# A change to a kernel

A Trainium2 kernel in raw Bass. Each change is traced through the code before it is run; then its result is given, and at the end why.

## The inputs

From the reference program:

~~~python
D_MODEL = 1024
BATCH = 1
SEQ = 1024
DEPTH = 1
DEC_BATCH = 8
DEC_SEQ = 1
PAST_LEN = 8192
PAGE_SIZE = 128
EPS = 1e-6
D_S5 = D_MODEL // 2
S5_GROUP_CH = 16
S5_GROUPS = D_S5 // S5_GROUP_CH
S5_STATE = 64
D_LRU = D_MODEL // 2
LRU_HEADS = 8
LRU_BW = D_LRU // LRU_HEADS
CONV_W = 4
LRU_C = 8.0
PEER_HEADS = 8
PEER_DQ = 256
PEER_DK = PEER_DQ // 2
N_KEYS = 128
N_EXPERTS = N_KEYS * N_KEYS
PEER_TOPK = 16
PEER_BLOCK = 128
D_IN = D_S5 + 2 * D_LRU + 2 * D_MODEL
SPLITS = (D_S5, D_S5 + D_LRU, D_S5 + 2 * D_LRU, D_S5 + 2 * D_LRU + D_MODEL)
kernel_name = "hybrid_s5_rglru_peer_step"
~~~

The reference program's inputs, by name, type and shape:

~~~text
x_prompt: float32 [1, 1024, 1024]
x_sample: float32 [8, 1, 1024]
state_s5_re: float32 [1, 8, 32, 64]
state_s5_im: float32 [1, 8, 32, 64]
state_lru_h: float32 [1, 8, 512]
state_conv: float32 [1, 8, 3, 512]
w_in: float32 [1, 1024, 3584]
s5_lam_re: float32 [1, 32, 64]
s5_lam_im: float32 [1, 32, 64]
s5_log_dt: float32 [1, 32]
s5_b_re: float32 [1, 32, 64, 16]
s5_b_im: float32 [1, 32, 64, 16]
s5_c_re: float32 [1, 32, 16, 64]
s5_c_im: float32 [1, 32, 16, 64]
s5_d: float32 [1, 512]
s5_w_glu: float32 [1, 512, 512]
s5_b_glu: float32 [1, 512]
conv_w: float32 [1, 4, 512]
conv_b: float32 [1, 512]
lru_w_a: float32 [1, 8, 64, 64]
lru_b_a: float32 [1, 8, 64]
lru_w_x: float32 [1, 8, 64, 64]
lru_b_x: float32 [1, 8, 64]
lru_lam: float32 [1, 8, 64]
w_proj_a: float32 [1, 512, 1024]
w_proj_b: float32 [1, 512, 1024]
w_out: float32 [1, 1024, 1024]
norm_mix: float32 [1, 1024]
norm_ffn: float32 [1, 1024]
peer_w_q: float32 [1, 1024, 2048]
peer_keys: float32 [1, 8, 2, 128, 128]
peer_u: float32 [1, 16384, 1024]
peer_v: float32 [1, 16384, 1024]
norm_final: float32 [1024]
~~~

## The kernel

This version passes the check below. Parts that the changes do not touch are left out, as marked.

~~~python
from contextlib import ExitStack
import numpy as np
import concourse.bass as bass
from concourse import mybir
F32 = mybir.dt.float32
U32 = mybir.dt.uint32
I32 = mybir.dt.int32
ALU = mybir.AluOpType
ACT = mybir.ActivationFunctionType
AX = mybir.AxisListType.X
P = 128
D = 1024
KT = D // P
SEQ = 1024
NS = 8
# ... lines 16 to 18 left out
CH = SEQ // C
N = C + NS
# ... lines 21 to 23 left out
QT = DB // P
SJ = 16
CONV = 4
HEADS = 8
TOPK = 16
NKEY = 128
# ... lines 30 to 35 left out
PAIR = 2
BT = HEADS * TOPK // PAIR
# ... lines 38 to 42 left out
SLOT = 2 * HEADS * TOPK
# ... lines 44 to 56 left out
AT_GATE, AT_GLU, AT_MIX, AT_OUT, AT_X2, AT_TR, AT_PROJ, AT_Q = 20, 51, 53, 62, 71, 74, 75, 81
SECOND_AT = 10
TRUNK_W = [("w_in", m) for m in range(28)] + [("w_glu", m) for m in range(4)]
# ... lines 60 to 70 stand in the diff
    kept = RESIDENT if c else HOMES
    return HOMES.index(weight(c, l)) if weight(c, l) in kept else None
RINGED = [[l for l in range(SLOTS if c else SLOTS0) if home(c, l) is None] for c in range(CH)]
def pair_of(c, l):
    name, m = weight(c, l)
    both = [k for k in RINGED[c] if weight(c, k) in ((name, m - m % 2), (name, m - m % 2 + 1)) and abs(k - l) < 2]
    return tuple(both)
PAIRS = [list(dict.fromkeys(pair_of(c, l) for l in RINGED[c])) for c in range(CH)]
def ring_at(c, l):
    return sum(len(PAIRS[k]) for k in range(c)) + PAIRS[c].index(pair_of(c, l))
# ... lines 81 to 86 left out
def at_s5_in(jp):
    return max(at_scan(PIECES * jp) - 2, 2)
# ... lines 89 to 121 left out
def own(c):
    return OWN if c else OWN0
def end(c):
    return OLD + own(c)
def final_at(c):
    return own(c) + 55 * (BC - own(c)) // OLD if c < CH - 1 else BT + 4
# ... lines 128 to 169 left out
def steps_at(c, t):
    old = BC - own(c - 1) if c else OLD
    return t * old // OLD if t <= OLD else old + t - OLD
def spread(batches, c):
    if c:
        yield from batches(c - 1, own(c - 1), BC, None)
    yield from batches(c, 0, own(c), c - 1 if c else None)
def paced(batches, c):
    steps, done = spread(batches, c), [0 if c else OLD]
    def upto(t):
        while done[0] < steps_at(c, t):
            next(steps)
            done[0] += 1
    return upto
class Arena:
    def __init__(self, tensor, at=0):
        self.tensor, self.at = tensor, at
    def take(self, *dims, dt=F32):
        n = int(np.prod(dims))
        v = self.tensor[:, self.at:self.at + n]
        self.at += n
        if dt != F32:
            v = v.bitcast(dt)
        if len(dims) == 2:
            v = v.rearrange("p (a b) -> p a b", a=dims[0])
        elif len(dims) == 3:
            v = v.rearrange("p (a b c) -> p a b c", a=dims[0], b=dims[1])
        return v
def build(nc, i_, o_):
    with ExitStack() as ctx:
        ARENA = 56784
        arena = ctx.enter_context(nc.sbuf_tensor("arena", [P, ARENA], F32))
        psum = ctx.enter_context(nc.psum_tensor("psum", [P, 8, 512], F32))
        hn_dram = nc.dram_tensor("hn_scratch", (NS, D), F32, kind="Internal").ap()
        s8_dram = nc.dram_tensor("s8_scratch", (NS, HEADS, 2 * NKEY), F32, kind="Internal").ap()
        def sem(name):
            return ctx.enter_context(nc.semaphore(name))
        T = Arena(arena)
# ... lines 208 to 219 left out
        hT_all = T.take(KT * N)
# ... lines 221 to 235 left out
        x_tok = Arena(arena, tok_at).take(2, D)
        assert tok_at + 2 * D <= T.at
        hn1 = yS.rearrange("p a b -> p (a b)")[:, 0:D]
        hns = rT.rearrange("p a b -> p (a b)")[:, 0:D]
# ... lines 240 to 246 left out
        ident = T.take(P)
# ... lines 248 to 252 left out
        nffnT, nfinT = T.take(KT), T.take(KT)
# ... lines 254 to 271 left out
        S = Arena(arena, s5_at)
# ... lines 273 to 288 left out
        bp = [W.take(2, SJ, 32) for _ in range(2)]
# ... lines 290 to 292 left out
        ident32 = W.take(32)
        HJ = SJ // 2
        big, big2 = W.take(HJ, SEG), W.take(HJ, SEG)
# ... lines 296 to 307 stand in the diff
        idxn = R.take(2 * HEADS, TOPK, dt=U32)
        gn = R.take(2 * HEADS, TOPK)
        dots_ = R.take(DOTS, PAIR)
        ac = R.take(DOTS, PAIR)
        wt = R.take(DOTS, PAIR)
        ss2, rt2 = R.take(1), R.take(1)
        uDiag = Arena(arena, R.at).take(QT, 4 * NS)
        i8 = R.take(TOPK)
        g8 = R.take(TOPK)
        iS = R.take(HEADS, dt=U32)
        gS, accS, acS, wS = (R.take(HEADS) for _ in range(4))
        w8 = R.take(HEADS, NS)
        mk, mk2 = R.take(NS), R.take(NS)
        qT0 = ga[:, 0:2, 0:P]
        kb0 = xc.rearrange("p a b -> p (a b)")[:, QT * N - 4 * NKEY:QT * N].rearrange("p (h s n) -> p h s n", h=2, s=2)
        sS = xc.rearrange("p a b -> p (a b)")[:, 0:4 * NKEY].rearrange("p (a b) -> p a b", a=4)
        nfs = hT_all[:, 0:D]
        ss = R.take(3)
        iota = R.take(16)
        assert R.at <= ARENA, R.at
        K = Arena(arena, s5_at)
        sM = K.take(4, NKEY)
        oh = K.take(4, 256)
# ... lines 331 to 358 left out
        home_in = [sem(f"home_in{k}") for k in range(len(HOMES))]
# ... lines 360 to 363 left out
        unit = sem("unit")
        evac = sem("evac")
# ... lines 366 to 369 left out
        bu_read = sem("bu_read")
# ... lines 371 to 379 left out
        hn_ok = sem("hn_ok")
        hns_out = sem("hns_out")
        tr_ok, tr_ev = sem("tr_ok"), sem("tr_ev")
# ... lines 383 to 391 left out
        uv_in = [sem(f"uv_in{k}") for k in range(UV)]
        u_used = sem("u_used")
        v_pe = sem("v_pe")
# ... lines 395 to 400 stand in the diff
        yo_ok = sem("yo_ok")
        y_out = [sem(f"y_out{k}") for k in range(2)]
        i8_ok, turn_mm, turn_ok = sem("i8_ok"), sem("turn_mm"), sem("turn_ok")
        hnS_in, nfs_in = sem("hnS_in"), sem("nfs_in")
# ... lines 405 to 408 left out
        PB = [psum[:, 0, :], psum[:, 1, :]]
        SB = [psum[:, 2, :], psum[:, 3, :]]
        YB = [psum[:, 4, :], psum[:, 5, :]]
# ... lines 412 to 414 left out
        PV = psum[:, 6:8, :]
        PVf = PV.rearrange("p a b -> p (a b)")
        PBf, SBf = [psum[:, k:k + 2, :].rearrange("p a b -> p (a b)") for k in (0, 2)]
        PS = psum[:, 4:6, :]
# ... lines 419 to 427 stand in the diff
        def halves(v):
            return v.rearrange("p (r n) -> p r n", r=2)
        def parities(v):
# ... lines 431 to 435 left out
        def _(sp):
            for half, landed in ((0, x0_in), (1, x_in)):
                cols = slice(KT // 2 * C * half, KT // 2 * C * half + KT // 2 * C)
                sp.dma_start(hT_all[:, cols], i_["xT"][:, cols]).then_inc(landed, 16)
            def load_weights(c, l):
                name, m = weight(c, l)
                w = i_[name][m // 2]
# ... lines 443 to 449 left out
                elif c == 0 and WEIGHTS0.index((name, m)) == l:
                    sp.dma_start(homes[k], w[:, m % 2]).then_inc(home_in[k], 16)
# ... lines 452 to 456 left out
            for g2 in range(2):
                sp.dma_start(ldt[64 * g2:64 * g2 + 64, :], i_["log_dt"][g2].partition_broadcast(64)).then_inc(step_in, 16)
            for name, dst in (("lam_re", lre), ("lam_im", lim), ("prm", prm), ("nmix", nmix)):
                sp.dma_start(dst, i_[name]).then_inc(step_in, 16)
            for l in range(2 * RING):
                load_weights(0, l)
            for name, dst in (("b_raw", braw), ("c_raw", craw), ("s5_0", s0), ("sconv", sconv), ("slru", slru),
                              ("convw3", convw3), ("nffnT", nffnT), ("nfinT", nfinT)):
                sp.dma_start(dst, i_[name]).then_inc(par_in, 16)
            sp.dma_start(bd, i_["lru_bd"]).then_inc(bd_in, 16)
            def load_x(c, last):
# ... lines 468 to 470 left out
                sp.dma_start(acc[0], i_["x_tok"][c * C:c * C + P, :]).then_inc(tok_in, 16)
                sp.dma_start(x_tok[:, 0], i_["x_tok"][c * C + P:c * C + 2 * P, :]).then_inc(tok_in, 16)
                if last:
                    sp.dma_start(x_tok[0:NS, 1], i_["x_tok"][SEQ:TOK, :]).then_inc(tok_in, 16)
            def next_columns(c):
                at, n = KT * C * (c + 1), KT * columns(c + 1)
                sp.wait_ge(x2_ok, 4 * (c + 1))
                sp.dma_start(hT_all[:, 0:n], i_["xT"][:, at:at + n]).then_inc(x_in, 16)
            def keys(pair, scores):
                need(sp, s_mm, scores)
                at = 4 * (pair % QT)
                sp.dma_start(kb[:, pair % 2], i_["keys"][:, at:at + 4, :]).then_inc(key_in[pair % 2], 16)
            def first_chunk():
                for l in range(2 * RING, SLOTS0):
# ... lines 485 to 494 left out
                    if l == 47:
                        load_x(0, False)
                        sp.dma_start(kb0, i_["keys"][:, 0:4, :]).then_inc(key0_in, 16)
            def chunk(c, last):
                for l in range(SLOTS):
                    if l == 52:
                        if last:
                            sp.wait_ge(x2_ok, 4 * (c + 1) + 2)
                            sp.dma_start(nfs, i_["norm_final"].partition_broadcast(P)).then_inc(nfs_in, 16)
                            sp.wait_ge(hn_ok, 2 * CH + 1)
                            sp.dma_start(hn_dram, hns[0:NS]).then_inc(hns_out, 16)
# ... lines 506 to 524 left out
            sp.dma_start(o_["conv_p"], halo).then_inc(st_out, 16)
            sp.dma_start(o_["conv_s"][:, :, 0:2, :], sconv[:, :, 1:3, :]).then_inc(st_out, 16)
            sp.dma_start(o_["conv_s"][:, :, 2, :], hsmp).then_inc(st_out, 16)
# ... lines 528 to 534 stand in the diff
            for t in range(2):
                sp.wait_ge(y_out[t], 16 * (CH + t))
            sp.wait_ge(st_out, 16 * 7)
        @block.gpsimd
        def _(pool):
            pool.memset(ident, 0.0).then_inc(cz, 1)
# ... lines 541 to 543 left out
            pool.affine_select(out=ident, in_=ident, compare_op=ALU.not_equal, fill=1.0, base=0,
# ... lines 545 to 592 left out
        def _(act):
            def af(out, in_, f, **kw):
                return nc.scalar.activation(out, in_, f, **kw)
# ... lines 596 to 604 left out
            def weigh(c, b):
                r = b % DOTS
                act.wait_ge(u_used, SLOT * c + PAIR * (b + 1))
# ... lines 608 to 620 left out
            def weigh_last():
                c, b, i = CH - 1, BC - 1, SLOT - PAIR
                r = b % DOTS
                act.wait_ge(u_used, SLOT * c + i + 1)
                af(ac[:, r, 0:1], dots_[:, r, 0:1], ACT.Gelu_apprx_tanh)
                act.drain()
                af(wt[:, r, 0:1], ac[:, r, 0:1], ACT.Copy, scale=flat(gn)[:, i:i + 1])
                act.drain()
                act.wait_ge(v_pe, pe_slots(c, i - PAIR))
                af(dg[:, PAIR * (b % 2)], ident2, ACT.Copy, scale=wt[:, r, 0:1]).then_inc(dg_ok, 1)
                act.wait_ge(u_used, SLOT * c + i + 2)
                af(ac[:, r, 1:2], dots_[:, r, 1:2], ACT.Gelu_apprx_tanh)
                act.drain()
                af(wt[:, r, 1:2], ac[:, r, 1:2], ACT.Copy, scale=flat(gn)[:, i + 1:i + 2]).then_inc(w_ok, 1)
                af(rt2, ones[:, 0:1], ACT.Sqrt)
            def batches(c, lo, hi, prev):
# ... lines 637 to 643 stand in the diff
                    elif stage == 2:
                        act.wait_ge(fm_ok, 2 * fc + t + 1)
                        af(rt2, ss2, ACT.Sqrt).then_inc(fr_ok, 1)
                    elif stage == 4 and (fc, t) == (CH - 1, 1):
                        rows = o_["y_prompt"][fc * C + t * P:fc * C + t * P + P, :]
                        for half in range(2):
                            cols = slice(512 * half, 512 * half + 512)
                            act.wait_ge(yo_ok, 2 * CH + half)
                            act.dma_start(rows[:, cols], acc[t][:, cols]).then_inc(y_out[t], 16)
                    elif stage == 4:
                        act.wait_ge(yo_ok, 2 * fc + t + 1)
                        act.dma_start(o_["y_prompt"][fc * C + t * P:fc * C + t * P + P, :], acc[t]).then_inc(y_out[t], 16)
                    if s == SECOND_AT:
# ... lines 657 to 664 stand in the diff
                        weigh(c, s)
                    yield
            def sample():
                act.wait_ge(turn_ok, 1)
                for h in range(0, HEADS, PAIR):
# ... lines 670 to 672 left out
                    for k in range(PAIR):
                        af(wS[:, h + k:h + k + 1], acS[:, h + k:h + k + 1], ACT.Copy, scale=gS[:, h + k:h + k + 1])
                    act.drain()
                    for k in range(PAIR):
                        af(w8[:, h + k], mk2, ACT.Copy, scale=wS[:, h + k:h + k + 1]).then_inc(w8_ok, 1)
            def sample_squares():
                act.wait_ge(adds_ok, 1)
                af(PSf[0:NS], x_tok[0:NS, 1], ACT.Square, accum_out=ss[0:NS, 0:1]).then_inc(sums_ok, 1)
            def sample_root():
                act.wait_ge(fms_ok, 1)
                af(ss[0:NS, 1:2], ss[0:NS, 0:1], ACT.Sqrt).then_inc(frs_ok, 1)
# ... lines 684 to 701 left out
            def first_lists(upto):
                def query(u, h, s, dst):
                    act.wait_ge(unit, u + 1)
                    af(dst, PB[s][:, 0:dst.shape[1]], ACT.Copy).then_inc(evac, 1)
                def scores(n, lists_, src):
# ... lines 707 to 716 left out
                    act.sem_inc(s_ev, 1)
                def root(n, t):
# ... lines 719 to 721 left out
                    act.sem_inc(rt2_ok, 1)
                def columns_of(n, t, banks):
                    act.wait_ge(tr_ok, n + 1)
                    af(gb[:, :, P * t:P * t + P], banks.rearrange("p a (k b) -> p (a k) b", b=P), ACT.Copy)
                    act.drain()
                    act.sem_inc(tr_ev, 1)
                def glu(q, n, cols):
                    act.wait_ge(glu_mm, n + 1)
                    af(rT[:, q, cols], GLUB[q][:, 0:P], ACT.Tanh, scale=0.5, bias=bglu[:, q:q + 1]).then_inc(glu_ev, 1)
# ... lines 731 to 736 left out
                act.sem_inc(tr_ev, 1)
                square_sum(0, 0, P, uvring[:, 0, 0:D])
                act.sem_inc(sq2_ok, 1)
# ... lines 740 to 754 left out
                act.sem_inc(sq2_ok, 1)
# ... lines 756 to 782 left out
            def chunk(c, last):
# ... lines 784 to 801 left out
                if last:
                    act.drain()
                    for r in range(4):
                        rows = slice(32 * r, 32 * r + 32)
                        af(uDiag[rows, :, NS * r:NS * r + NS], uS[rows, :, C:N], ACT.Copy).then_inc(smp_in, 1)
                act.wait_ge(halo_ok, c + 1)
                af(xl[:, :, 0:CONV - 1], halo, ACT.Copy)
                for q in range(QT):
                    upto(at_in(U_XL + q) + 1)
                    act.wait_ge(unit, units(c) + U_XL + q + 1)
                    af(xl[:, q, CONV - 1:CONV - 1 + n], PB[q % 2][:, 0:n], ACT.Copy).then_inc(evac, 1)
                for q in range(QT):
# ... lines 814 to 818 left out
                    if first and q == 1:
# ... lines 820 to 824 left out
                        af(flat(kT[:, 0:QT]), PV[:, 0, 0:P], ACT.Copy).then_inc(kt_ok, 1)
# ... lines 826 to 831 left out
                def mixing_gate(m):
                    u = ga_unit(c, m)
                    act.wait_ge(unit, units(c) + u + 1)
                    dst = (ga if m < KT else gb)[:, m % KT, 0:n]
                    if m == KT:
                        act.wait_ge(halo_ok, c + 2)
                    af(dst, PB[u % 2][:, 0:n], ACT.Tanh, scale=0.5).then_inc(evac, 1)
# ... lines 839 to 877 left out
                for q in range(QT):
                    act.wait_ge(unit, units(c) + U_GLU + q + 1)
                    af(rT[:, q, 0:n], PB[q % 2][:, 0:n], ACT.Tanh, scale=0.5, bias=bglu[:, q:q + 1]).then_inc(evac, 1)
# ... lines 881 to 883 left out
                act.sem_inc(sq2_ok, 1)
# ... lines 885 to 890 left out
                act.sem_inc(rt2_ok, 1)
                upto(AT_TR)
                act.wait_ge(tr_ok, c + 2)
# ... lines 894 to 898 left out
                act.sem_inc(tr_ev, 1)
                for h in range(HEADS):
                    for s in range(2):
# ... lines 902 to 907 left out
                        af(qT[:, s, 0:n], PB[s][:, 0:n], ACT.Copy).then_inc(evac, 1)
# ... lines 909 to 919 left out
                    act.sem_inc(s_ev, 1)
# ... lines 921 to 928 left out
            act.sem_inc(sum_ok, 1)
# ... lines 930 to 935 left out
            for k in range(KT):
                af(raw[:, k], hT[0][:, k], ACT.Copy, scale=nmix[:, k:k + 1]).then_inc(raw_in, 1)
            norm_root(0, C)
            for q in range(2):
                act.wait_ge(raw_ok, q + 1)
                act.sem_inc(evac, 1)
# ... lines 942 to 957 left out
        def _(dve):
# ... lines 959 to 965 left out
            def stt(out, a, s1, b, op0=ALU.mult, op1=ALU.add):
                return V.scalar_tensor_tensor(out=out, in0=a, scalar=s1, in1=b, op0=op0, op1=op1)
# ... lines 968 to 972 left out
            def settled(ins):
                dve.wait_ge(dve_done, marked(ins))
# ... lines 975 to 978 left out
            def norm_mean(c, n):
                dve.wait_ge(ss_ok, c + 1)
                ts(rstd[:, 0:n], SB[0][:, 0:n], 1.0 / D, EPS).then_inc(ms_ok, 1)
# ... lines 982 to 984 left out
            def norm_scale(c, n, ks):
                for k in ks:
                    stt(hT[c][:, k, 0:n], hT[c][:, k, 0:n], nmix[:, k:k + 1], rstd[:, 0:n], ALU.mult, ALU.mult).then_inc(hT_ok, 1)
# ... lines 988 to 1028 left out
            dve.sem_inc(set_a, 1)
# ... lines 1030 to 1054 left out
            dve.sem_inc(set_a, 1)
# ... lines 1056 to 1113 left out
            dve.sem_inc(bp_ok, 1)
# ... lines 1115 to 1134 left out
            def c_tables():
# ... lines 1136 to 1146 left out
                dve.sem_inc(s5_ok, 1)
# ... lines 1148 to 1179 left out
            def s5(c, jp):
# ... lines 1181 to 1188 left out
                dve.wait_ge(bu_ok, SJ // 2 * c + jp + 1)
                tt(by4[0], bu, cos4, ALU.mult)
                tt(by4[1], bu, sin4, ALU.mult).then_inc(bu_read, 1)
                dve.wait_ge(bu_read, SJ // 2 * c + jp + 1)
# ... lines 1193 to 1217 left out
                if jp >= 2:
                    dve.wait_ge(y_mm, SJ // 2 * c + jp - 1)
# ... lines 1220 to 1244 left out
            def topk(n, rows, tiles, weights, experts):
# ... lines 1246 to 1284 left out
                tt(esh[0:rows, 0:tiles], CT, CT[:, :, 0:1].to_broadcast([rows, tiles, 16]), ALU.subtract).then_inc(cs_ok, 1)
# ... lines 1286 to 1305 left out
            def first_topk(between):
# ... lines 1307 to 1353 left out
                tt(esh[:, 0], CT, CT[:, 0:1].to_broadcast([P, 16]), ALU.subtract).then_inc(cs_ok, 1)
                dve.drain()
                dve.sem_inc(best_ok, 1)
# ... lines 1357 to 1373 left out
                dve.sem_inc(idx_ok, 1)
# ... lines 1375 to 1378 left out
            def add_sums(c, t):
                dve.drain()
                dve.wait_ge(v_pe, pe_slots(c, SLOT // 2 * (t + 1)))
                tt(acc[t][:, 0:512], PV[:, 0], acc[t][:, 0:512], ALU.add)
                for r, o in zip((0, HP), TURNED[1]):
                    v = acc[t][r:r + HP, 512:D]
# ... lines 1385 to 1389 left out
            def mean_square(c, t):
                dve.wait_ge(sum_ok, 2 * c + t + 2)
                ts(ss2, ss2, 1.0 / D, EPS).then_inc(fm_ok, 1)
            def scale_y(c, t):
                dve.wait_ge(fr_ok, 2 * c + t + 1)
# ... lines 1395 to 1401 stand in the diff
                for cols in [slice(0, D)] if (c, t) != (CH - 1, 1) else [slice(0, 512), slice(512, D)]:
                    stt(acc[t][:, cols], acc[t][:, cols], rt2[:, 0:1], weights[:, cols], ALU.mult, ALU.mult).then_inc(yo_ok, 1)
            def dots(c, b):
                for k in range(PAIR):
                    i = PAIR * b + k
# ... lines 1407 to 1414 stand in the diff
                    t = i // (SLOT // 2)
                    dve.drain()
                    dve.wait_ge(w_ok, dve_slots(c, i) + 1)
                    stt(acc[t], uvring[:, place(c, i) % UV, D:2 * D], wt[:, b % DOTS, PAIR - 1:PAIR], acc[t]).then_inc(v_dve, 1)
            def batches(c, lo, hi, prev):
                for s in range(lo, hi):
                    fc, t, stage = final_stage(c, s, prev)
                    if stage == 1:
                        add_sums(fc, t)
                    elif stage == 2:
                        mean_square(fc, t)
# ... lines 1426 to 1432 stand in the diff
                        row(c, s - 1)
                    elif s == 0 and prev is not None:
                        row(prev, BC - 1)
                    yield
            def spread_lists():
                rows = slice(0, NS * HEADS)
                blocks = ident[rows, 0:NS * HEADS]
# ... lines 1440 to 1442 left out
                for dst, src in ((spread_i, i8), (spread_g, g8)):
                    tt(dst[rows], src[rows].unsqueeze(1).to_broadcast([NS * HEADS, NS, TOPK]),
                       sample_of[rows].unsqueeze(2).to_broadcast([NS * HEADS, NS, TOPK]), ALU.mult)
                dve.drain()
                dve.sem_inc(i8_ok, 1)
            def turned_lists():
# ... lines 1449 to 1452 left out
                dve.sem_inc(turn_ok, 1)
            def sample():
                dve.wait_ge(hnS_in, 16 * NS)
                for h in range(HEADS):
# ... lines 1457 to 1463 stand in the diff
                tt(x_tok[0:NS, 1], PSf[0:NS], x_tok[0:NS, 1], ALU.add).then_inc(adds_ok, 1)
            def sample_mean():
                dve.wait_ge(sums_ok, 1)
                ts(ss[0:NS, 0:1], ss[0:NS, 0:1], 1.0 / D, EPS).then_inc(fms_ok, 1)
            def sample_scale():
                dve.wait_ge(frs_ok, 1)
                V.reciprocal(ss[0:NS, 1:2], ss[0:NS, 1:2])
                dve.drain()
                dve.wait_ge(nfs_in, 16)
                stt(x_tok[0:NS, 1], x_tok[0:NS, 1], ss[0:NS, 1:2], nfs[0:NS], ALU.mult, ALU.mult).then_inc(yos_ok, 1)
            def mix(c, m, u, cols, bank):
                dve.wait_ge(unit, u + 1)
                A, B2 = ga[:, m, cols], gb[:, m, cols]
                n = cols.stop - cols.start
                stt(A, A, 1.0, bank[0][:, 0:n], ALU.add, ALU.mult)
                settled(stt(B2, B2, 1.0, bank[1][:, 0:n], ALU.add, ALU.mult))
                stt(hT[c][:, m, cols], A, 0.5, B2, ALU.mult, ALU.add).then_inc(mix_ok, 1)
            def residual_half(t, rn, banks, half):
                v = x2_at[t][0:rn, 512 * half:512 * half + 512]
                stt(v, banks[half][0:rn], 0.5, v, ALU.mult, ALU.add).then_inc(x2_ok, 1)
            def residual(t, rn, banks):
# ... lines 1485 to 1491 left out
                for half in range(2):
                    residual_half(t, rn, banks, half)
            def first_lists(upto):
                def mean(n, t):
                    dve.wait_ge(sq2_ok, n + 1)
                    ts(ss[:, t:t + 1], ss[:, t:t + 1], 1.0 / D, EPS)
                    dve.drain()
                    dve.sem_inc(ms2_ok, 1)
                def root_inverse(n, t):
                    dve.wait_ge(rt2_ok, n + 1)
                    V.reciprocal(ss[:, t:t + 1], ss[:, t:t + 1])
                    dve.drain()
                    dve.sem_inc(root_ok, 1)
                def scale(n, t):
                    dve.wait_ge(nf_ok, n + 1)
                    stt(hn_at[t], x2_at[t], ss[:, t:t + 1], PBf, ALU.mult, ALU.mult).then_inc(hn_ok, 1)
                def gated(q, n, cols, done):
                    dve.wait_ge(glu_ev, n + 1)
                    stt(uS[:, q, cols], rT[:, q, cols], 1.0, yS[:, q, cols], ALU.add, ALU.mult).then_inc(done, 1)
                early, late = slice(0, P), slice(P, C)
                for q in range(QT):
# ... lines 1513 to 1520 left out
                dve.wait_ge(tr_ok, 1)
                for k in range(KT // 2, KT):
                    ts(gb[:, k, 0:P], x2T[:, P * k:P * k + P], nffnT[:, k:k + 1])
                dve.drain()
                dve.sem_inc(cols_ok, 1)
# ... lines 1526 to 1545 left out
                dve.sem_inc(idx_ok, 1)
# ... lines 1547 to 1552 left out
                for h in range(2, HEADS + 1):
# ... lines 1554 to 1569 left out
                    dve.sem_inc(idx_ok, 1)
                upto(end(0))
            def chunk(c, last):
# ... lines 1573 to 1604 left out
                for q in range(QT):
                    dve.wait_ge(evac, evacs(c) + U_GLU + q + 1)
                    stt(uS[:, q, 0:n], rT[:, q, 0:n], 1.0, yS[:, q, 0:n], ALU.add, ALU.mult).then_inc(a_ok, 1)
# ... lines 1608 to 1613 left out
                for t, rn, r0 in rows_of(last):
                    residual(t, rn, OUTB[t])
                upto(AT_X2 + 1)
                dve.wait_ge(sq2_ok, c + 2)
                for t, rn, r0 in rows_of(last):
                    ts(ss[0:rn, t:t + 1], ss[0:rn, t:t + 1], 1.0 / D, EPS)
                dve.drain()
                dve.sem_inc(ms2_ok, 1)
                upto(AT_X2 + 2)
                dve.wait_ge(rt2_ok, c + 2)
                for t, rn, r0 in rows_of(last):
                    V.reciprocal(ss[0:rn, t:t + 1], ss[0:rn, t:t + 1])
                dve.drain()
                dve.wait_ge(nf_ok, c + 2)
                for t, rn, r0 in rows_of(last):
                    stt(hn_at[t][0:rn], x2_at[t][0:rn], ss[0:rn, t:t + 1], PBf[0:rn], ALU.mult, ALU.mult).then_inc(hn_ok, 1)
                for h in range(HEADS):
                    upto(at_q(h))
                    dve.wait_ge(s_ev, lists(c) + h + 1)
                    for piece, _ in enumerate(topk(lists(c) + h, P, 2, lambda t, h=h: gn[:, HEADS * t + h],
                                                   lambda t, h=h: idxn[:, HEADS * t + h])):
                        if not last:
                            if (h, piece) == (2, 1):
                                norm_mean(c + 1, columns(c + 1))
                            elif (h, piece) == (3, 1):
                                norm_root_inverse(c + 1, columns(c + 1))
                            elif h == 3 and piece >= 2:
# ... lines 1641 to 1643 left out
                    dve.sem_inc(idx_ok, 1)
# ... lines 1645 to 1666 left out
        def _(pe):
            mm = nc.tensor.matmul
# ... lines 1669 to 1684 left out
            def project(c, u, l, rhs, k, n):
# ... lines 1686 to 1689 left out
                for t in range(k):
                    if c == 0 and u == U_U:
                        pe.wait_ge(raw_in, t + 1)
                    elif c == 0 and u == U_U + 2:
                        pe.wait_ge(hT_ok, t + 1)
                    ins = mm(PB[u % 2][:, 0:n], w[:, P * t:P * t + P], rhs[:, t, 0:n], start=(t == 0), stop=(t == k - 1))
                ins.then_inc(unit, 1)
            def s5_in(c, jp):
                q = jp // 2
                if jp >= 1:
                    pe.wait_ge(bu_read, SJ // 2 * c + jp)
                elif c >= 2:
                    pe.wait_ge(yo_ok, 2 * (c - 1))
                pe.wait_ge(evac, evacs(c) + U_U + q + 1)
                for part in range(2):
                    for r in range(2):
                        for j in (2 * jp, 2 * jp + 1):
                            o = 32 * (j % 4)
                            ins = mm(SB[j % 2][:, 2 * SEG * part:2 * SEG * part + 2 * SEG], wT[o:o + 32, QT * (2 * r + part) + q],
                                     uS[o:o + 32, q, 2 * SEG * r:2 * SEG * r + 2 * SEG], start=(r == 0), stop=(r == 1))
                ins.then_inc(bu_ok, 1)
            def s5_out(c, jp, n):
                q = jp // 2
                if jp % 2 == 0:
                    if q >= 2:
                        pe.wait_ge(z_ok, QT * c + q - 1)
                    for k, cols in ((0, slice(0, 2 * SEG)), (QT, slice(2 * SEG, C))) + (((0, slice(C, N)),) if n > C else ()):
                        for o in range(0, P, 32):
                            mm(YB[q % 2][o:o + 32, cols], kT[o:o + 32, k + q], uS[o:o + 32, q, cols],
                               start=cols.start == 0, stop=False)
                pe.wait_ge(h_ok, SJ // 2 * c + jp + 1)
# ... lines 1721 to 1744 left out
            def tables():
                pe.wait_ge(bp_ok, 1)
                pe.wait_ge(const_ok, CONSTS)
                for k, bank in enumerate(SB + YB):
                    for j in range(SJ):
                        o = 32 * (j % 4)
                        ins = mm(bank[o:o + 32, P * (j // 4):P * (j // 4) + P], bp[k // 2][:, k % 2, j], ident, start=True, stop=True)
                ins.then_inc(bt_mm, 1)
                for j in range(SJ):
                    o, at = 32 * (j % 4), 32 * (j // 4)
                    for part in range(2):
                        ins = mm(PV[o:o + 32, 0, at:at + 32], bp[1][:, part, j], craw[:, part, j],
                                 start=(part == 0), stop=(part == 1))
                ins.then_inc(bt_mm, 1)
            def row_everywhere(dst, row, done):
                for k in range(KT):
# ... lines 1761 to 1767 stand in the diff
                    pe.wait_ge(yo_ok, 2 * c + 1)
                    row_everywhere(PBf, nfinT, fin_ok)
                elif s == 2 and prev is not None and c < CH - 1:
                    pe.wait_ge(ms_ok, c + 2)
                    row_everywhere(SBf, nfinT, fin_ok)
            def values(c, b):
                if b % BT == 0:
                    pe.wait_ge(sum_ok, 2 * c + b // BT + 1)
                pe.wait_ge(dg_ok, BC * c + b + 1)
                for k in range(PAIR):
                    i = PAIR * b + k
                    if not on_dve(SLOT * c + i):
                        last = i - i % (SLOT // 2) + SLOT // 2
# ... lines 1781 to 1795 left out
            def turn_lists():
                rows = slice(0, NS * HEADS)
                pe.wait_ge(i8_ok, 1)
                for k, lists_ in enumerate((spread_i, spread_g)):
                    ins = mm(SB[0][:, HEADS * k:HEADS * k + HEADS], lists_[rows].rearrange("p a b -> p (a b)"), head_of[rows],
                             start=True, stop=True)
                ins.then_inc(turn_mm, 1)
            def sample():
                for h in range(HEADS):
                    pe.wait_ge(w8_ok, h + 1)
                    for half in range(2):
                        at = D + 512 * half
                        ins = mm(PS[0:NS, half], w8[:, h], uvring[:, sample_place(h) % UV, at:at + 512],
                                 start=(h == 0), stop=(h == HEADS - 1))
                    ins.then_inc(vs_pe, 1)
            def transposes(t, rn, dst):
                for k in range(KT):
                    ins = nc.tensor.transpose(dst(k), hn_at[t][0:rn, P * k:P * k + P], ident[0:rn, 0:rn])
                return ins
            def mix_side(w, side, banks, cols):
                src = (uS, gy)[side]
                for t in range(QT):
                    ins = mm(banks[side][:, 0:cols.stop - cols.start], w[:, 512 * side + P * t:512 * side + P * t + P],
                             src[:, t, cols], start=(t == 0), stop=(t == QT - 1))
                return ins
            def mix(c, l, banks, cols):
                w = slot(c, l)
                mix_side(w, 1, banks, cols)
                mix_side(w, 0, banks, cols).then_inc(unit, 1)
            def out(c, l, k, rows):
                w = slot(c, l)
                for t, rn, r0 in rows:
                    if t == 2:
                        for part in range(4):
                            ins = mm(sample_out(part), hT[c][:, k, r0:r0 + rn], w[:, 256 * part:256 * part + 256],
# ... lines 1831 to 1836 left out
            def first_lists(upto):
# ... lines 1838 to 1845 left out
                def transpose(k):
                    return nc.tensor.transpose(x2T[:, P * k:P * k + P], x2_at[0][:, P * k:P * k + P], ident)
# ... lines 1848 to 1852 left out
                pe.wait_ge(bu_read, SJ // 2)
# ... lines 1854 to 1884 left out
                ins.then_inc(tr_ok, 1)
# ... lines 1886 to 1910 left out
                pe.wait_ge(hn_ok, 1)
                head(1, U_Q01)
                for i, k in enumerate(LAST_FIRST):
                    pe.wait_ge(mix_ok, KT + i + 1)
                    w = slot(0, U_OUT1 - 4 + k)
                    for half in range(2):
                        ins = mm(PB[half], hT[0][:, k, late], w[:, 512 * half:512 * half + 512], start=(i == 0), stop=(i == KT - 1))
                    ins.then_inc(unit, 1)
                    if i % 3 == 0:
                        upto(OLD + 2 + i // 3)
                pe.wait_ge(x2_ok, 4)
                row_everywhere(PBf, nffnT, nf_ok)
                upto(OLD + 5)
                pe.wait_ge(hn_ok, 2)
                transposes(1, P, lambda k: psum[:, 4 + k // 4, P * (k % 4):P * (k % 4) + P]).then_inc(tr_ok, 1)
                pe.wait_ge(tr_ev, 2)
                pe.wait_ge(s_ev, 2)
                for h in range(2, HEADS):
                    for s in range(2):
                        upto(at0_proj(h, s))
                        query(U_Q1 + 2 * (h - 2) + s, s, slice(0, C), U_MIX0 + 2 * h + s - 1)
# ... lines 1932 to 1936 left out
                    for t, rn, r0 in rows_of(False):
                        for s in range(2):
                            ins = mm(YB[h % 2][:, NKEY * (2 * t + s):NKEY * (2 * t + s) + NKEY], qT[:, s, r0:r0 + rn],
# ... lines 1940 to 1957 left out
            def chunk(c, last):
# ... lines 1959 to 2008 left out
                if last:
                    pe.wait_ge(bu_read, SJ // 2 * (c + 1))
# ... lines 2011 to 2023 left out
                for m in range(KT):
# ... lines 2025 to 2030 left out
                    mix(c, 32 + m, MIXB[m % 2], slice(0, n))
# ... lines 2032 to 2039 left out
                pe.wait_ge(x2_ok, 4 * c + 2)
                row_everywhere(PBf, nffnT, nf_ok)
                upto(AT_TR)
                pe.wait_ge(hn_ok, 2 * (c + 1) + (1 if last else 0))
                for t, rn, r0 in rows_of(last):
                    ins = transposes(t, rn, lambda k, t=t: psum[:, 0, NS * k:NS * k + NS] if t == 2 else
                                     psum[:, 2 + 2 * t + k // 4, P * (k % 4):P * (k % 4) + P])
                ins.then_inc(tr_ok, 1)
                pe.wait_ge(tr_ev, c + 2)
                for h in range(HEADS):
                    for s in range(2):
# ... lines 2051 to 2057 left out
                    for t, rn, r0 in rows_of(last):
                        for s in range(2):
                            dst = SB[h % 2][0:rn, NKEY * s:NKEY * s + NKEY] if t == 2 else \
                                YB[h % 2][:, NKEY * (2 * t + s):NKEY * (2 * t + s) + NKEY]
                            ins = mm(dst, qT[:, s, r0:r0 + rn], kb[:, h // 2 % 2, 2 * (h % 2) + s],
# ... lines 2063 to 2078 left out
def kernel(**inputs):
# ... lines 2080 to 2111 left out
    ins = {
        "xT": x_columns, "x_tok": x, "w_in": paired(w_in), "w_glu": paired(tiles(a["s5_w_glu"][0])),
        "w_ab": paired(np.concatenate([tiles(a["w_proj_a"][0]), tiles(a["w_proj_b"][0])], axis=2)),
        "w_out": paired(a["w_out"][0].reshape(KT, P, D)),
        "lam_re": states(a["s5_lam_re"][0]), "lam_im": states(a["s5_lam_im"][0]),
        "log_dt": a["s5_log_dt"][0].reshape(SJ, 2).T,
# ... lines 2118 to 2128 left out
    ins = {f"in_{k}": np.ascontiguousarray(v) for k, v in ins.items()}
# ... lines 2130 to 2132 left out
    i_ = {k[3:]: nc.dram_tensor(k, v.shape, F32, kind="ExternalInput").ap() for k, v in ins.items()}
# ... lines 2134 to 2146 left out
~~~

## The check

Each version is built for the chip and then run in the instruction-level simulator with its race detector on. The run must end, and the outputs must be finite and agree with the reference within bounds. A version can fail by a data race, a semaphore race, a deadlock, NaN or inf, wrong values, a read of memory that it has not written, or a refusal by the build. The simulator fills memory that was never written with NaN and refuses most reads of bytes that still belong to an earlier tile.

## Change 1, to the kernel above

~~~diff
--- before.py
+++ after.py
@@ -60,11 +60,9 @@
 MIX_W, OUT_W, QUERY_W = [[(name, m) for m in range(n)] for name, n in (("w_ab", 8), ("w_out", 8), ("w_q", 16))]
 WEIGHTS0 = TRUNK_W + MIX_W + OUT_W + QUERY_W[0:2] + MIX_W + QUERY_W[2:4] + OUT_W + QUERY_W[4:16] + QUERY_W[0:4]
 WEIGHTS = TRUNK_W + MIX_W + OUT_W + QUERY_W
-RESIDENT = (("w_out", 1), ("w_out", 2), ("w_out", 3), ("w_out", 4), ("w_out", 5),
-            ("w_out", 6), ("w_out", 7))
-PARKED = (("w_out", 0),)
+RESIDENT = tuple(("w_out", m) for m in range(8))
 GLU_W = tuple(("w_glu", m) for m in range(4))
-HOMES = RESIDENT + PARKED + GLU_W + tuple(MIX_W)
+HOMES = RESIDENT + GLU_W + tuple(MIX_W)
 def weight(c, l):
     return WEIGHTS[l] if c else WEIGHTS0[l]
 def home(c, l):
@@ -296,12 +294,12 @@
         assert W.at <= T.at + UV * 2 * D
         R = Arena(arena, T.at)
         uvring = R.take(UV, 2 * D)
-        hn = [R.take(D) for _ in range(2)]
+        hn = R.take(D)
         acc = [R.take(D) for _ in range(2)]
         rows_ = uvring.rearrange("p a b -> p (a b)")
         GLU_AT, MIX_AT = 6 * D, 8 * D
         assert W.at <= T.at + GLU_AT and MIX_AT + KT * D <= UV * 2 * D
-        homes = [R.take(D) for _ in RESIDENT] + [acc[1]] \
+        homes = [R.take(D) for _ in RESIDENT] \
             + [rows_[:, GLU_AT + DB * k:GLU_AT + DB * k + DB] for k in range(QT)] \
             + [rows_[:, MIX_AT + D * k:MIX_AT + D * k + D] for k in (LAST_FIRST.index(m) for m in range(KT))]
         dg = R.take(2 * PAIR, HP)
@@ -395,6 +393,7 @@
         v_dve = sem("v_dve")
         w_ok, dg_ok = sem("w_ok"), sem("dg_ok")
         second_ok = sem("second_ok")
+        switch_ok, switched = sem("switch_ok"), sem("switched")
         fin_in = sem("fin_in")
         sum_ok, add_ok = sem("sum_ok"), sem("add_ok")
         fm_ok, fr_ok = sem("fm_ok"), sem("fr_ok")
@@ -419,9 +418,11 @@
         PSf = PS.rearrange("p a b -> p (a b)")
         x2T = PVf
         x2_at = [acc[0], x_tok[:, 0], x_tok[:, 1]]
-        hn_at = [hn[0], hn1, hns]
+        hn_at = [hn, hn1, hns]
         def flat(v):
             return v.rearrange("p a b -> p (a b)")
+        switch_rows = [psum[:, 2:4, 256:512],
+                       psum.rearrange("p (a b) n -> p a b n", a=2)[:, :, 0:2, 264:264 + P]]
         raw = flat(gb)[:, 0:KT * C].rearrange("p (a b) -> p a b", a=KT)
         def sample_out(part):
             return SB[part // 2][32 * part:32 * part + NS, 256 * (part % 2):256 * (part % 2) + 256]
@@ -528,7 +529,7 @@
             sp.wait_ge(hns_out, 16)
             sp.wait_ge(yo_ok, 2 * CH - 1)
             for t in range(NS):
-                sp.dma_start(hn[0][16 * t:16 * t + 16], hn_dram[t].partition_broadcast(16)).then_inc(hnS_in, 16)
+                sp.dma_start(hn1[16 * t:16 * t + 16], hn_dram[t].partition_broadcast(16)).then_inc(hnS_in, 16)
             sp.wait_ge(yos_ok, 1)
             sp.dma_start(o_["y_sample"], x_tok[0:NS, 1]).then_inc(ys_out, 16)
             sp.wait_ge(ys_out, 16)
@@ -637,7 +638,7 @@
                 for s in range(lo, hi):
                     fc, t, stage = final_stage(c, s, prev)
                     if stage == 0 and (fc, t) == (CH - 2, 1):
-                        act.dma_start(hn[1], i_["norm_final"].partition_broadcast(P)).then_inc(fin_in, 16)
+                        act.dma_start(hn1, i_["norm_final"].partition_broadcast(P)).then_inc(fin_in, 16)
                     elif stage == 1:
                         act.wait_ge(add_ok, 2 * fc + t + 1)
                         af(PVf, acc[t], ACT.Square, accum_out=ss2).then_inc(sum_ok, 1)
@@ -657,8 +658,7 @@
                         if prev is not None:
                             act.wait_ge(y_out[1], 16 * c)
                             act.wait_ge(yo_ok, 2 * c)
-                        af(acc[1], x_tok[:, 0], ACT.Copy)
-                        af(hn[1], hn1, ACT.Copy).then_inc(second_ok, 1)
+                        af(acc[1], x_tok[:, 0], ACT.Copy).then_inc(second_ok, 1)
                     if (c, s) == (CH - 1, BC - 1):
                         weigh_last()
                     elif s < BC:
@@ -1395,7 +1395,7 @@
                 settled(V.reciprocal(rt2, rt2))
                 if (c, t) == (CH - 2, 1):
                     dve.wait_ge(fin_in, 16)
-                    weights = hn[1]
+                    weights = hn1
                 else:
                     dve.wait_ge(fin_ok, final_rows(c, t))
                     weights = SBf if t and c < CH - 1 else PBf
@@ -1407,8 +1407,19 @@
                     at = place(c, i)
                     dve.wait_ge(uv_in[at % UV], 16 * (at // UV + 1))
                     u = uvring[:, at % UV, 0:D]
-                    V.tensor_tensor_reduce(out=u, in0=u, in1=hn[i // (SLOT // 2)], scale=1.0, scalar=0.0, op0=ALU.mult,
+                    V.tensor_tensor_reduce(out=u, in0=u, in1=hn, scale=1.0, scalar=0.0, op0=ALU.mult,
                                            op1=ALU.add, accum_out=dots_[:, b % DOTS, k:k + 1]).then_inc(u_used, 1)
+            def second_rows(c):
+                dve.wait_ge(second_ok, c + 1)
+                dve.wait_ge(switch_ok, c + 1)
+                stt(hn[:, 0:512].rearrange("p (a n) -> p a n", a=2), acc[1][:, 0:512].rearrange("p (a n) -> p a n", a=2),
+                    ss[:, 1:2], switch_rows[0], ALU.mult, ALU.mult)
+                for a in range(2):
+                    cols = slice(512 + 256 * a, 768 + 256 * a)
+                    ins = stt(hn[:, cols].rearrange("p (b n) -> p b n", b=2), acc[1][:, cols].rearrange("p (b n) -> p b n", b=2),
+                              ss[:, 1:2], switch_rows[1][:, a], ALU.mult, ALU.mult)
+                settled(ins)
+                dve.sem_inc(switched, 1)
             def row(c, b):
                 i = PAIR * b + PAIR - 1
                 if on_dve(SLOT * c + i) and (c, b) != (CH - 1, BC - 1):
@@ -1426,7 +1437,7 @@
                     elif stage == 3:
                         scale_y(fc, t)
                     if s == BT:
-                        dve.wait_ge(second_ok, c + 1)
+                        second_rows(c)
                     if s < BC:
                         dots(c, s)
                     if 0 < s <= BC:
@@ -1457,7 +1468,7 @@
                     at = sample_place(h)
                     dve.wait_ge(uv_in[at % UV], 16 * (at // UV + 1))
                     u = uvring[:, at % UV, 0:D]
-                    V.tensor_tensor_reduce(out=u, in0=u, in1=hn[0], scale=1.0, scalar=0.0, op0=ALU.mult,
+                    V.tensor_tensor_reduce(out=u, in0=u, in1=hn1, scale=1.0, scalar=0.0, op0=ALU.mult,
                                            op1=ALU.add, accum_out=accS[:, h:h + 1]).then_inc(us_used, 1)
             def sample_sums():
                 dve.wait_ge(vs_pe, HEADS)
@@ -1761,7 +1772,14 @@
                     ins = mm(dst[:, P * k:P * k + P], row[:, k:k + 1].to_broadcast([P, P]), ident, start=True, stop=True)
                 ins.then_inc(done, 1)
             def final_row(c, s, prev):
-                if s == final_at(c) - 1:
+                if s == BT - 3:
+                    for k in range(KT):
+                        at = switch_rows[0][:, k // 2, P * (k % 2):P * (k % 2) + P] if k < QT else \
+                            switch_rows[1][:, (k - QT) // 2, k % 2]
+                        ins = mm(at, nffnT[:, k:k + 1].to_broadcast([P, P]), ident, start=True, stop=True)
+                    ins.then_inc(switch_ok, 1)
+                elif s == final_at(c) - 1:
+                    pe.wait_ge(switched, c + 1)
                     pe.wait_ge(evac, evacs(c + 1) + U_MIX if c < CH - 1 else evacs(CH))
                     row_everywhere(PBf, nfinT, fin_ok)
                 elif s == BC + 2:
~~~

### Trace

1. The hunks, in order.
- `RESIDENT` becomes eight `w_out` weights and `PARKED` goes, so `HOMES` keeps its length.
- `hn` becomes one `[P, D]` buffer. `homes` gains one resident slot and loses the one on `acc[1]`.
- Semaphores `switch_ok` and `switched` are added.
- `hn_at[0]` is the single `hn`. `switch_rows` names banks 2 and 3 columns 256:512, and banks 0, 1, 4 and 5 columns 264:392.
- The SP sample broadcast goes to `hn1`, and so does the ACT load of `norm_final`.
- ACT drops the copy `hn[1] <- hn1`; `second_ok` moves to the `acc[1]` copy.
- DVE takes the final weights from `hn1`, every `dots` reads `hn`, `second_rows` is new and is called at `s == BT`, and `sample` reads `hn1`.
- PE writes the `nffnT` rows at `s == BT - 3`, and waits for `switched` before the final row.

2. Space. `hn` shrinks by D floats and `homes` takes D more from `R`. The sum is unchanged, so `assert R.at <= ARENA` holds as before. `HOMES` is now `("w_out", 0..7)`, then GLU, then MIX, in the order of `homes`: 8 + 4 + 8. `kept = RESIDENT if c` now keeps `w_out` 0, and `acc[1]` is no longer its home. `pair_of` drops weights that are not ringed, so the ring follows. Closed.

3. Shapes in `second_rows`. BT = 8·16/2 = 64. The first `stt` covers 512 columns as [P, 2, 256] against banks 2 and 3. The next two cover 256 columns each as [P, 2, 128], against banks 0, 1 and then 4, 5. PE writes k = 0..3 to bank 2+k//2 at 256+128·(k%2), and k = 4..7 to bank 4·((k-4)//2)+k%2 at 264. The columns correspond. Each `stt` has one PSUM tensor input, the other in SBUF, and the scalar `ss[:, 1:2]` in SBUF, which is legal for VectorE. Closed.

4. Does `acc[1]` still hold x2 of tile 1 at s = 64? ACT fills it at s = 10 and increments `second_ok`; DVE waits for `c + 1`. The first `row` that adds into `acc[1]` has i >= 128, so b >= 64, called at s >= 65, after `second_rows`. Closed by the order of `batches`. `ss[:, 1:2]` is next rewritten in the following chunk's residual phase near AT_X2 = 71. The sample root writes `ss[0:NS, 1:2]`, but `adds_ok` comes from the sample sums; where that call stands is left out.

5. Is `hn1` free for `norm_final`? It holds tile 1's normalised rows, whose readers are now only the PE transposes. Stage 0 for (CH-2, 1) is expected in the new batches of chunk CH-1, since `prev` supplies it, though `final_stage` is left out. ACT has by then passed `act.wait_ge(tr_ok, c + 2)`, which the transposes raise, and issues the DMA itself afterwards. The sample broadcast waits for `yo_ok, 2 * CH - 1`, after that `scale_y` has read `hn1`. Closed.

6. Can the new waits form a cycle? PE raises `switch_ok` at s = 61 with no wait; DVE takes it at s = 64; PE needs `switched` at `final_at(c) - 1`, which for the last chunk is 64+4-1 = 67. DVE's path to s = 64 needs ACT, PE and gathers for earlier slots. No cycle appears there.

7. PSUM use by `switch_rows`. S5 inputs use SB columns up to 4·SEG, projections use PB columns 0:n, and S5 outputs use YB columns 0:n. The bytes look chosen to lie beside these. Two questions remain. First, each of the eight matmuls has `start=True`, and the Trainium skill's PSUM page says this clears the written bits of the whole bank in the quadrants written. `s5_out` keeps a YB group open over two jp values with `stop=False`; if s = 61 falls inside such a pair, the next matmul overwrites a partial sum. Second, the read in `second_rows` has no wait against PE's next projection into bank 0 or 1, which is a same-bank access on the chip. Both depend on the time of s = 61..64, hence on OWN and `at_scan`, which are left out. They remain possible, not shown.

8. The single `hn` itself. Before the change, tile 0 of chunk c was written into `hn[0]` while the remaining batches of chunk c-1, all of tile 1 by then, read `hn[1]`. Now `dots` reads `in1=hn` for both. Who writes `hn`? `second_rows` does, and so does `stt(hn_at[t][0:rn], ...)` in DVE's `chunk`, which comes directly after `upto(AT_X2 + 2)`, that is after `upto(73)`.

9. Have all old dots been issued at t = 73? `steps_at(c, t)` gives `t * old // OLD` for t <= OLD, with old = BC - own(c-1). All old steps are issued only at t = OLD. So the question is whether OLD can be 73 or less. Its line is left out, but the printed code bounds it.
- If OLD < 73, `upto(73)` would itself run `batches(c, 0, ...)`, and `dots(c, 0)` would read `hn` before this chunk's `stt` writes it, already in the version before the change.
- If OLD lay from 73 up to the time of `at_q(0)`, then `upto(at_q(0))` would run `dots(c, 0)` ahead of the first `topk`. That `dots` waits for `uv_in` of a gather that needs the indices of list 0, produced later on the same DVE queue, and the passing version would hang.
With AT_Q = 81 as the start of the query lists (`at_q` itself is left out), OLD must be about 81 or more.

10. Hand run with OLD = 81 as the smallest such value. With own(c-1) below 61, as the choice of PSUM columns suggests, old is at least 68. At t = 73, 73·68//81 = 61 steps are done; 7 remain, batches 121..127 of chunk c-1, i = 242..255. A larger OLD leaves more. Before, these read `hn[1]`, which changed only at SECOND_AT of the new chunk. Now DVE overwrites `hn` with tile 0 of chunk c, and later `upto` calls issue `dots(c-1, 121..127)` with `in1=hn`.

11. Could a later line restore `hn`? `second_rows` runs only at s == BT = 64, already past for chunk c-1. `hn_ok` and `tr_ok` concern the transposes, not the old `dots`. No staging or second copy of tile 0 remains: `hn_at = [hn, hn1, hns]`. The suspicion stays open and leads to a fault.

12. Would the race detector see it? The writer and the `dots` readers of `hn` are all DVE instructions, and a `dve.drain()` stands between the old `dots` issued before the write and the write; whether the detector would see the later ones stays open. The bytes are written and finite. The dot products for the last slots of tile 1 use rows of other tokens, so gelu weights and summed expert values are wrong in those token rows for chunks 0 to CH-2. Several experts per token are mis-weighted, which is far beyond rounding.

13. Weighing. The overwritten `hn` follows from the pacing on every schedule, provided that OLD exceeds 73, which the passing order of `topk` and `dots` requires. The bank sharing and cleared bits of step 7 are possible and hang on unseen timings; a reported bank conflict would come earlier than the comparison. The forecast is finite but wrong prompt outputs.

Verdict before the run: it gives wrong values (chance of passing: 17 in 100).

### Result

The version failed with a data race.

~~~text
PsumBankConflict: PSUM bank conflict (core 0): PE WRITE(psum) and the earlier Activation READ(psum) both use PSUM bank 1, partitions 0-31, and nothing orders them: the earlier instruction is Activation instruction #457 and engine PE is only synchronized with Activation instructions through #456.
Prior Instruction I-5422 : ACT Activation wait:S[unit]>=98 out=[dt.float32@arena_set+17936:[[56784, 128], [1, 256]]] in=[dt.float32@psum_set+512:[[4096, 128], [1, 256]], 0, 1, 0] func=ActivationFunctionType.Gelu_apprx_tanh  update:S[evac]++1
Current Instruction I-18299 :  PE Matmult out=[dt.float32@psum_set+776:[[4096, 128], [1, 128]]] in=[dt.float32@arena_set+27048:[[56784, 128], [1, 128]], dt.float32@arena_set+27810:[[56784, 128], [0, 128]]] start_tensor_calc=True stop_tensor_calc=True tile_size=(128, 128) tile_position=(0, 0) 
~~~

## Trying a fix

The PE write at `psum` element 776 = 512 + 264 is `switch_rows[1]` in bank 1: k = 5 of the new matmuls at `s == BT - 3`. The Activation instruction #457 is the Gelu that reads 256 columns of `PB[1]` from element 512 after `unit` reaches 98. PE is ordered only behind #456, and the new matmuls wait for nothing; other columns of a bank do not help. The five other banks borrowed have the same exposure, and `start=True` can clear bits of a YB sum. A repair must supply the second rows without PSUM: through DRAM. Step 10's slip is mended too: the `stt` into `hn` likely runs before the last old dots, so all three engines run their old batches further before their next step.

~~~diff
--- before.py
+++ after.py
@@ -200,4 +200,5 @@
         psum = ctx.enter_context(nc.psum_tensor("psum", [P, 8, 512], F32))
         hn_dram = nc.dram_tensor("hn_scratch", (NS, D), F32, kind="Internal").ap()
+        rows_dram = nc.dram_tensor("rows_scratch", (P, D), F32, kind="Internal").ap()
         s8_dram = nc.dram_tensor("s8_scratch", (NS, HEADS, 2 * NKEY), F32, kind="Internal").ap()
         def sem(name):
@@ -394,5 +395,5 @@
         w_ok, dg_ok = sem("w_ok"), sem("dg_ok")
         second_ok = sem("second_ok")
-        switch_ok, switched = sem("switch_ok"), sem("switched")
+        rows_out, rows_in = sem("rows_out"), sem("rows_in")
         fin_in = sem("fin_in")
         sum_ok, add_ok = sem("sum_ok"), sem("add_ok")
@@ -422,6 +423,4 @@
         def flat(v):
             return v.rearrange("p a b -> p (a b)")
-        switch_rows = [psum[:, 2:4, 256:512],
-                       psum.rearrange("p (a b) n -> p a b n", a=2)[:, :, 0:2, 264:264 + P]]
         raw = flat(gb)[:, 0:KT * C].rearrange("p (a b) -> p a b", a=KT)
         def sample_out(part):
@@ -639,4 +638,6 @@
                     fc, t, stage = final_stage(c, s, prev)
                     if stage == 0 and (fc, t) == (CH - 2, 1):
+                        act.dma_start(rows_dram, hn1).then_inc(rows_out, 16)
+                        act.wait_ge(rows_out, 16 * CH)
                         act.dma_start(hn1, i_["norm_final"].partition_broadcast(P)).then_inc(fin_in, 16)
                     elif stage == 1:
@@ -659,4 +660,7 @@
                             act.wait_ge(y_out[1], 16 * c)
                             act.wait_ge(yo_ok, 2 * c)
+                        if c < CH - 1:
+                            act.dma_start(rows_dram, hn1).then_inc(rows_out, 16)
+                            act.wait_ge(rows_out, 16 * (c + 1))
                         af(acc[1], x_tok[:, 0], ACT.Copy).then_inc(second_ok, 1)
                     if (c, s) == (CH - 1, BC - 1):
@@ -664,4 +668,8 @@
                     elif s < BC:
                         weigh(c, s)
+                    if s == BT - 1:
+                        act.wait_ge(u_used, SLOT * c + SLOT // 2)
+                        act.wait_ge(rows_out, 16 * (c + 1))
+                        act.dma_start(hn, rows_dram).then_inc(rows_in, 16)
                     yield
             def sample():
@@ -890,5 +898,5 @@
                 act.drain()
                 act.sem_inc(rt2_ok, 1)
-                upto(AT_TR)
+                upto(max(AT_TR, OLD))
                 act.wait_ge(tr_ok, c + 2)
                 for t, banks in ((0, psum[:, 2:4]), (1, psum[:, 4:6])):
@@ -1412,13 +1420,5 @@
             def second_rows(c):
                 dve.wait_ge(second_ok, c + 1)
-                dve.wait_ge(switch_ok, c + 1)
-                stt(hn[:, 0:512].rearrange("p (a n) -> p a n", a=2), acc[1][:, 0:512].rearrange("p (a n) -> p a n", a=2),
-                    ss[:, 1:2], switch_rows[0], ALU.mult, ALU.mult)
-                for a in range(2):
-                    cols = slice(512 + 256 * a, 768 + 256 * a)
-                    ins = stt(hn[:, cols].rearrange("p (b n) -> p b n", b=2), acc[1][:, cols].rearrange("p (b n) -> p b n", b=2),
-                              ss[:, 1:2], switch_rows[1][:, a], ALU.mult, ALU.mult)
-                settled(ins)
-                dve.sem_inc(switched, 1)
+                dve.wait_ge(rows_in, 16 * (c + 1))
             def row(c, b):
                 i = PAIR * b + PAIR - 1
@@ -1631,5 +1631,5 @@
                 dve.drain()
                 dve.sem_inc(ms2_ok, 1)
-                upto(AT_X2 + 2)
+                upto(max(AT_X2 + 2, OLD))
                 dve.wait_ge(rt2_ok, c + 2)
                 for t, rn, r0 in rows_of(last):
@@ -1773,12 +1773,5 @@
                 ins.then_inc(done, 1)
             def final_row(c, s, prev):
-                if s == BT - 3:
-                    for k in range(KT):
-                        at = switch_rows[0][:, k // 2, P * (k % 2):P * (k % 2) + P] if k < QT else \
-                            switch_rows[1][:, (k - QT) // 2, k % 2]
-                        ins = mm(at, nffnT[:, k:k + 1].to_broadcast([P, P]), ident, start=True, stop=True)
-                    ins.then_inc(switch_ok, 1)
-                elif s == final_at(c) - 1:
-                    pe.wait_ge(switched, c + 1)
+                if s == final_at(c) - 1:
                     pe.wait_ge(evac, evacs(c + 1) + U_MIX if c < CH - 1 else evacs(CH))
                     row_everywhere(PBf, nfinT, fin_ok)
@@ -2058,5 +2051,5 @@
                 pe.wait_ge(x2_ok, 4 * c + 2)
                 row_everywhere(PBf, nffnT, nf_ok)
-                upto(AT_TR)
+                upto(max(AT_TR, OLD))
                 pe.wait_ge(hn_ok, 2 * (c + 1) + (1 if last else 0))
                 for t, rn, r0 in rows_of(last):
~~~

No borrowed PSUM write remains. The rows leave `hn1` before `norm_final` or the next chunk overwrites it, and enter `hn` only after `u_used` counts the 128 first-half slots. DVE runs its old steps before `hn` is rewritten, and ACT and PE theirs before they wait for `tr_ok` and `hn_ok`, where OLD lies later. The main risk is a deadlock, should a left-out Pool order place work of the new lists before the last old gathers. A left-out pacing assumption could also break. Passing is somewhat likelier than not. Chance of passing: 62 in 100.

The patched version was refused by the build.

~~~text
AssertionError: semaphore name "rows_in" already allocated
  line 2146, in kernel: build(nc, i_, o_)
  line 397, in build: rows_out, rows_in = sem("rows_out"), sem("rows_in")
  line 205, in sem: return ctx.enter_context(nc.semaphore(name))
~~~

### A second try, on top of the first

The run shows nothing yet about the fault or its cure: the build stopped before any instruction ran, so the first try's patch fell short in a name only. The message says that a semaphore named "rows_in" is already allocated, raised by the first try's line `rows_out, rows_in = sem("rows_out"), sem("rows_in")`, through `sem`. A left-out line likely allocates the earlier one. Besides the refusal, the Python variable would then be rebound, so changing the string alone could misdirect any left-out use of `rows_in`. The repair gives both new semaphores, and the new DRAM tensor, names of their own at every use: allocation, the two stores, the waits and the reload. Names beginning with `second_tile` serve. The bank conflict's cause and the `hn` pacing stay as recounted.

~~~diff
--- before.py
+++ after.py
@@ -200,5 +200,5 @@
         psum = ctx.enter_context(nc.psum_tensor("psum", [P, 8, 512], F32))
         hn_dram = nc.dram_tensor("hn_scratch", (NS, D), F32, kind="Internal").ap()
-        rows_dram = nc.dram_tensor("rows_scratch", (P, D), F32, kind="Internal").ap()
+        second_tile_dram = nc.dram_tensor("second_tile_scratch", (P, D), F32, kind="Internal").ap()
         s8_dram = nc.dram_tensor("s8_scratch", (NS, HEADS, 2 * NKEY), F32, kind="Internal").ap()
         def sem(name):
@@ -395,5 +395,5 @@
         w_ok, dg_ok = sem("w_ok"), sem("dg_ok")
         second_ok = sem("second_ok")
-        rows_out, rows_in = sem("rows_out"), sem("rows_in")
+        second_tile_out, second_tile_in = sem("second_tile_out"), sem("second_tile_in")
         fin_in = sem("fin_in")
         sum_ok, add_ok = sem("sum_ok"), sem("add_ok")
@@ -638,6 +638,6 @@
                     fc, t, stage = final_stage(c, s, prev)
                     if stage == 0 and (fc, t) == (CH - 2, 1):
-                        act.dma_start(rows_dram, hn1).then_inc(rows_out, 16)
-                        act.wait_ge(rows_out, 16 * CH)
+                        act.dma_start(second_tile_dram, hn1).then_inc(second_tile_out, 16)
+                        act.wait_ge(second_tile_out, 16 * CH)
                         act.dma_start(hn1, i_["norm_final"].partition_broadcast(P)).then_inc(fin_in, 16)
                     elif stage == 1:
@@ -661,6 +661,6 @@
                             act.wait_ge(yo_ok, 2 * c)
                         if c < CH - 1:
-                            act.dma_start(rows_dram, hn1).then_inc(rows_out, 16)
-                            act.wait_ge(rows_out, 16 * (c + 1))
+                            act.dma_start(second_tile_dram, hn1).then_inc(second_tile_out, 16)
+                            act.wait_ge(second_tile_out, 16 * (c + 1))
                         af(acc[1], x_tok[:, 0], ACT.Copy).then_inc(second_ok, 1)
                     if (c, s) == (CH - 1, BC - 1):
@@ -670,6 +670,6 @@
                     if s == BT - 1:
                         act.wait_ge(u_used, SLOT * c + SLOT // 2)
-                        act.wait_ge(rows_out, 16 * (c + 1))
-                        act.dma_start(hn, rows_dram).then_inc(rows_in, 16)
+                        act.wait_ge(second_tile_out, 16 * (c + 1))
+                        act.dma_start(hn, second_tile_dram).then_inc(second_tile_in, 16)
                     yield
             def sample():
@@ -1420,5 +1420,5 @@
             def second_rows(c):
                 dve.wait_ge(second_ok, c + 1)
-                dve.wait_ge(rows_in, 16 * (c + 1))
+                dve.wait_ge(second_tile_in, 16 * (c + 1))
             def row(c, b):
                 i = PAIR * b + PAIR - 1
~~~

Unique names remove the refusal, and any left-out use of `rows_in` again reaches its own semaphore. The count of semaphores equals that of the failing version, which was built. What remains untested is the first try's substance: the DRAM round trip, whose waits cover both buffers, and the earlier finish of the old batches. A wait cycle through left-out Pool work is the chief risk, followed by a hidden user of `hn1`. Passing remains somewhat likelier than not. Chance of passing: 60 in 100.

The patched version passed the check.

The run confirms the patched version as a whole; it was not run on a chip. The order before `hn` is rewritten was not tested alone, and its need rests on left-out values of OLD. The patch cures the conflict but gives up the recomputation, and where OLD is above 73 DVE now issues all old batches before it scales the new chunk's rows. "A repair must supply the second rows without PSUM" is false: waits that order the new writes and DVE's reads against the other accesses to each bank would also remove the conflict. That "The five other banks borrowed have the same exposure" was not shown: the report names bank 1 alone, and the matmuls into banks 2, 3 and 0 that stand before it in the same loop drew no report.

## Why change 1 failed

The deciding rule is in the Trainium skill's PSUM page: a TensorE write and a ScalarE access to one bank and quadrant must be ordered, even at disjoint columns. Placing the rows beside the projection's columns protects bytes, not the bank. Before the change `final_row` had no branch for `s == BT - 3`, and its matmuls at `final_at(c) - 1` stood behind a wait on `evac`.

A chip could be harmed too: the same page measures `PSUM_COLLISION` and wrong reads when such accesses overlap. Whether these two overlap in time was not run.

The trace in hindsight. Step 7 came close and stopped. It said of `switch_rows` that "The bytes look chosen to lie beside these" and asked about DVE's read against a later projection. It never asked about PE's own new write against ACT's read of a projection. Step 6 had noted "PE raises `switch_ok` at s = 61 with no wait" but tested that only for a cycle.

The printed code showed the gap: the branch for `final_at(c) - 1` has `pe.wait_ge(evac, ...)`, while the new one has nothing. Step 13 called the conflict only possible, although it said such a report would come before the comparison.

The fault of steps 8 to 12, tile 0 overwriting `hn` before the old batches end, was not shown by any run. The patched version rules it out by running `upto` to at least OLD on DVE, ACT and PE before the rows are written and transposed. Step 10 was wrong that the old `hn[1]` "changed only at SECOND_AT": the ACT load of `norm_final` for (CH-2, 1) wrote it too.

To carry over. When a change puts a new matmul into free columns of a PSUM bank that another engine also reads or writes, look for an order, direct or through other engines, between the matmul and that engine's accesses to the same bank and quadrant, both earlier and later; disjoint columns order nothing.
